# Two transformer layers: pooling mixer, sliding-window attention, gated feed-forward blocks

A Trainium2 kernel in Tile, and a series of changes to it. Each change is traced through the code, then its result is given.

The kernel carries 512 tokens of width 1024, as four 128-row blocks in `x`, through a windowed pooling mixer and a feed-forward block, then through attention with sinks and a second feed-forward block. Most float32 operands are split into a rounded `F32R` part and its remainder, and `mm3` adds three PE products of these parts into a PSUM bank. The weights are 95 units: DMAs on `nc.sync` bring most of them into two `raw` buffers, and ScalarE, VectorE and GpSimd split them into slots a few units ahead of PE. The down projection forms sums of weight and activation quarters so that seven block products replace eight, in `pass1` and `pass2`. PE, ScalarE, VectorE and GpSimd each keep the order of the code through `tc.manual_schedule(engines=ORDERED)`; data dependences and the release of tile slots order the engines against each other.

## The inputs

The reference program's inputs, by name, type and shape:

~~~text
x: float32 [1, 512, 1024]
positions: int32 [1, 512]
mix_pre_g: float32 [2, 1024]
mix_post_g: float32 [2, 1024]
pool_w: float32 [1, 4, 256, 256]
pool_scale: float32 [1, 1024]
kv_norm_g: float32 [1024]
w_kv: float32 [1024, 512]
w_q: float32 [1, 1024, 1024]
w_o: float32 [1, 1024, 1024]
sinks: float32 [1, 16]
ffn_pre_g: float32 [2, 1024]
ffn_post_g: float32 [2, 1024]
ffn_w_in: float32 [2, 1024, 5632]
ffn_conv_w: float32 [2, 3, 5632]
ffn_conv_b: float32 [2, 5632]
ffn_w_out: float32 [2, 2816, 1024]
~~~

## The kernel

This version passes the check below.

~~~python
import math
from contextlib import ExitStack
import numpy as np
import concourse.bass as bass
import concourse.tile as tile
from concourse import mybir
F32 = mybir.dt.float32
F32R = mybir.dt.float32r
I32 = mybir.dt.int32
AF = mybir.ActivationFunctionType
ALU = mybir.AluOpType
PSUM = bass.MemoryType.PSUM
P = 128
S = 512
D = 1024
NB = S // P
KC = D // P
FF = 2816
NF = FF // P
NH = 16
NKV = 4
HD = 64
WINDOWS = (2, 4, 8, 16)
EPS = 1e-6
SCALE = 1.0 / math.sqrt(HD)
NEG = -1e30
THETA = 10000.0
NP = NF // 2
U_POOL = 0
U_IN = (1, 53)
U_D1 = (23, 75)
U_D2 = (34, 86)
U_D3 = (37, 89)
U_K, U_V, U_Q, U_O = 43, 44, 45, 49
N_UNITS = 95
N_SLOTS = 3
W_OUT = (23, 66)
W_SHIFT = -9
C_ID = 0
C_GAIN = 128
C_LATE = C_GAIN + 24
C_MASK = C_LATE
C_FREQ = C_MASK + 256
C_CONV = C_FREQ + 32
C_END = C_CONV + 2 * 44 * 4
EDGE = max(WINDOWS)
TWO_PI = 2.0 * math.pi
MAGIC = 12582912.0
def _pieces(v, bits, n):
    out = []
    for _ in range(n - 1):
        q = 2.0 ** (math.floor(math.log2(v)) + 1 - bits)
        c = math.floor(v / q) * q
        out.append(c)
        v -= c
    out.append(float(np.float32(v)))
    return out
def build(nc, tc, ctx, a, out):
    ctx_mix = ExitStack()
    pw = ctx.enter_context(tc.tile_pool(name="pw", bufs=N_SLOTS))
    pc = ctx.enter_context(tc.tile_pool(name="pc", bufs=1))
    ps = ctx.enter_context(tc.tile_pool(name="ps", bufs=8, space=PSUM))
    pd = ctx.enter_context(tc.tile_pool(name="pd", bufs=1, space=bass.MemoryType.DRAM))
    def bank(name):
        return ps.tile([P, 512], F32, tag="ps", name=name)
    warm = pc.tile([P, P], F32, tag="t4", name="warm", bufs=3)
    nc.vector.memset(warm, 1.0)
    row = pc.tile([P, D], F32, tag="bc", name="row", bufs=2)
    nc.vector.memset(row, 0.0)
    nc.sync.dma_start(row[0:1], a["pool_scale"])
    x = [pc.tile([P, D], F32, tag="x", name=f"x{b}", bufs=4) for b in range(NB)]
    def new_xT(name):
        h = pc.tile([P, NB, KC, P], F32R, tag="xTh", name=f"xTh_{name}")
        l = pc.tile([P, NB, KC, P], F32R, tag="xTl", name=f"xTl_{name}")
        return h, l
    xT = new_xT("f0")
    for h in range(2):
        nc.sync.dma_start(x[0][:, h * 512 : (h + 1) * 512], a["x"][0][:, h * 512 : (h + 1) * 512])
    cst = pc.tile([P, C_FREQ], F32, tag="cst", name="cst")
    nc.sync.dma_start(cst[:, :C_LATE], a["cst"][:, :C_LATE])
    ident = cst[:, C_ID : C_ID + P]
    mask = cst[:, C_MASK : C_MASK + 256]
    def gain_col(which, kc):
        o = C_GAIN + which * KC + kc
        return cst[:, o : o + 1]
    convs = {}
    def load_conv(l):
        convs[l] = pc.tile([P, 44 * 4], F32, tag="conv", name=f"conv{l}")
        o = C_CONV + l * 44 * 4
        nc.sync.dma_start(convs[l], a["cst"][:, o : o + 44 * 4])
    def conv_col(l, ch, k):
        o = ch * 4 + k
        return convs[l][:, o : o + 1]
    mhalf = pc.tile([P, 1], F32, tag="mhalf", name="mhalf")
    nc.gpsimd.memset(mhalf, -0.5)
    raws, slots, homes = {}, {}, {}
    def dram(name, n, dt=F32):
        return pd.tile([P, n], dt, tag=name, name=name)
    sums = [[dram(f"t{l}_{p}", 1536) for p in range(NP)] for l in range(2)]
    sums4 = [[dram(f"t4_{l}_{m}", 2048) for m in range(3)] for l in range(2)]
    ready = {i: [dram(f"{n}{i}", 2048) for n in ("hi", "lo")] for i in (U_K, U_V, U_Q, U_Q + 1)}
    def source(i):
        for l in range(2):
            if U_D1[l] <= i < U_D2[l]:
                p = i - U_D1[l]
                return 2048, [(0, a["ws"][W_OUT[l] + p][:, 0:512]), (512, sums[l][p][:, :])]
            if U_D2[l] <= i < U_D3[l]:
                m = i - U_D2[l]
                n = min(NP - 4 * m, 4) * 512
                return n, [(0, sums4[l][m][:, 0:n])]
            if U_D3[l] <= i < U_D3[l] + 6:
                m = i - U_D3[l]
                q = range(2 * m, min(2 * m + 2, NP))
                return len(q) * 1024, [((p % 2) * 1024, a["ws"][W_OUT[l] + p][:, 1024:2048]) for p in q]
        return 2048, [(0, a["ws"][i if i < U_D1[0] else i + W_SHIFT])]
    def load(i):
        if i in raws or i in ready or i >= N_UNITS:
            return
        r = pw.tile([P, 2048], F32, tag="raw", name=f"raw{i}", bufs=2)
        for o, src in source(i)[1]:
            nc.sync.dma_start(r[:, o : o + src.shape[1]], src)
        raws[i] = r
    def new_slot(i):
        pool, t = homes.get(i, (pw, ""))
        return tuple(pool.tile([P, 2048], F32R, tag=n + t, name=f"{n}{i}") for n in ("wh", "wl"))
    def prepare(i, h):
        r = pc.tile([P, 1024], F32, tag="t4", name=f"r{i}_{h}", bufs=3)
        hi = pc.tile([P, 1024], F32R, tag="t4", name=f"h{i}_{h}", bufs=3)
        s = slice(h * 1024, (h + 1) * 1024)
        nc.sync.dma_start(r, a["ws"][i + W_SHIFT][:, s])
        for k in range(4):
            c = slice(k * 256, (k + 1) * 256)
            g = gain_col(1 if i >= U_Q else 2, h * 4 + k)
            nc.scalar.activation(hi[:, c], r[:, c], AF.Identity, scale=g)
            nc.vector.scalar_tensor_tensor(r[:, c].bitcast(F32R), r[:, c], g, hi[:, c].bitcast(F32), ALU.mult, ALU.subtract)
        nc.sync.dma_start(ready[i][0][:, s], hi.bitcast(F32))
        nc.sync.dma_start(ready[i][1][:, s], r)
    def scale(i, q):
        load(i)
        o = C_GAIN + (1 if i >= U_Q else 2) * KC + 2 * q
        r3 = raws[i][:, q * 512 : (q + 1) * 512].rearrange("p (k c) -> p k c", k=2)
        nc.gpsimd.tensor_tensor(r3, r3, cst[:, o : o + 2].unsqueeze(2).to_broadcast([P, 2, 256]), ALU.mult)
    deferred = []
    def piece(i, q, low=None, defer=False):
        if q == 0:
            load(i)
            slots[i] = new_slot(i)
        s = slice(q * 512, (q + 1) * 512)
        r, hi, lo = raws[i][:, s], slots[i][0][:, s], slots[i][1][:, s]
        nc.scalar.copy(hi, r)
        def rest():
            (low or nc.vector).tensor_tensor(lo, r, hi.bitcast(F32), ALU.subtract)
            if q == 3:
                for k in (1, 2):
                    load(i + k)
        if defer:
            deferred.append(rest)
        else:
            rest()
    def split(i):
        if i in slots or i >= N_UNITS:
            return
        if i in ready:
            slots[i] = new_slot(i)
            for t, src in zip(slots[i], ready[i]):
                nc.sync.dma_start(t.bitcast(F32), src)
            for k in (1, 2):
                load(i + k)
            return
        load(i)
        r = raws[i]
        if U_K <= i < U_O:
            for q in range(4):
                scale(i, q)
            for q in range(4):
                piece(i, q)
            return
        hi, lo = new_slot(i)
        n = source(i)[0]
        w = min(n, 1024) if n != 1536 else 768
        for o in range(0, n, w):
            s = slice(o, o + w)
            nc.scalar.copy(hi[:, s], r[:, s])
            nc.vector.tensor_tensor(lo[:, s], r[:, s], hi[:, s].bitcast(F32), ALU.subtract)
        slots[i] = (hi, lo)
        for k in (1, 2):
            load(i + k)
    def ahead(i, n=N_SLOTS):
        for k in range(i, i + n):
            split(k)
    def bcast_row(ap, name):
        t = pc.tile([P, D], F32, tag="bc", name=name, bufs=2)
        nc.sync.dma_start(t, ap.partition_broadcast(P))
        return t
    def rstd_of(src, junk, name):
        ss = pc.tile([P, 4], F32, tag="ss", name=f"ss_{name}", bufs=6)
        for h in range(2):
            nc.scalar.activation(junk[:, h * 512 : (h + 1) * 512], src[h], AF.Square, scale=1.0 / math.sqrt(D),
                                 accum_out=ss[:, h : h + 1])
            if h == 0:
                add_eps(ss, 0)
        return rstd_end(ss)
    def add_eps(ss, h):
        nc.gpsimd.tensor_scalar(ss[:, h : h + 1], ss[:, h : h + 1], EPS, None, ALU.add)
    def rstd_end(ss):
        nc.gpsimd.tensor_tensor(ss[:, 2:3], ss[:, 0:1], ss[:, 1:2], ALU.add)
        nc.gpsimd.tensor_tensor(ss[:, 3:4], ss[:, 2:3], mhalf, ALU.pow)
        return ss[:, 3:4]
    def halves(t):
        return [t[:, h * 512 : (h + 1) * 512] for h in range(2)]
    def post_norm(b, acc, grow, name):
        t = pc.tile([P, D], F32, tag="t4", name=f"pt_{name}{b}", bufs=3)
        r = rstd_of(acc, t, f"p_{name}{b}")
        gs, ts_, xs = halves(grow), halves(t), halves(x[b])
        for h in range(2):
            nc.vector.tensor_tensor(ts_[h], acc[h], gs[h], ALU.mult)
        for h in range(2):
            nc.vector.scalar_tensor_tensor(xs[h], ts_[h], r, xs[h], ALU.mult, ALU.add)
    xna, xnr = {}, {}
    def pre_a(b):
        xna[b] = pc.tile([P, D], F32, tag="t4", name=f"xn_a{b}", bufs=3)
        xnr[b] = rstd_of(halves(x[b]), xna[b], f"n_a{b}")
    def pre_b(b):
        for h in range(2):
            nc.scalar.activation(halves(xna[b])[h], halves(x[b])[h], AF.Identity, scale=xnr[b])
    def pre_norm(b, grow, name):
        xn = pc.tile([P, D], F32, tag="t4", name=f"xn_{name}{b}", bufs=3)
        r = rstd_of(halves(x[b]), xn, f"n_{name}{b}")
        for h in range(2):
            o, i = halves(xn)[h], halves(x[b])[h]
            nc.vector.scalar_tensor_tensor(o, i, r, halves(grow)[h], ALU.mult, ALU.mult)
        return xn
    def transpose_in(b, xn, xT, name):
        for h in range(2):
            pt = bank(f"tr_{name}{b}{h}")
            for k in range(4):
                kc = h * 4 + k
                nc.tensor.transpose(pt[:, k * P : (k + 1) * P], xn[:, kc * P : (kc + 1) * P], ident)
            hi = xT[0][:, b, h * 4 : (h + 1) * 4, :].rearrange("p k t -> p (k t)")
            lo = xT[1][:, b, h * 4 : (h + 1) * 4, :].rearrange("p k t -> p (k t)")
            nc.scalar.copy(hi, pt)
            nc.vector.tensor_tensor(lo, pt, hi.bitcast(F32), ALU.subtract)
    def mm3(acc, ah, al, bh, bl, first, last):
        nc.tensor.matmul(acc, ah, bh, start=first, stop=False)
        nc.tensor.matmul(acc, ah, bl, start=False, stop=False)
        nc.tensor.matmul(acc, al, bh, start=False, stop=last)
    pm = ctx_mix.enter_context(tc.tile_pool(name="mix", bufs=1, reuse_waits="tile"))
    band = pm.tile([P, 4, 2 * P + EDGE], F32, tag="band", name="band")
    nc.sync.dma_start(band[:, :, P + EDGE :], a["band"][:, :, P + EDGE :])
    nc.sync.dma_start(x[1], a["x"][1])
    nc.sync.dma_start(band[:, :, : P + EDGE], a["band"][:, :, : P + EDGE])
    load(U_POOL)
    nc.sync.dma_start(x[2], a["x"][2])
    nc.sync.dma_start(x[3], a["x"][3])
    post_row = bcast_row(a["mix_post_g"][0], "mpost0")
    load(U_IN[0])
    pre_row = bcast_row(a["ffn_pre_g"][0], "fpre0")
    load(U_IN[0] + 1)
    nc.sync.dma_start(cst[:, C_LATE:C_FREQ], a["cst"][:, C_LATE:C_FREQ])
    load_conv(0)
    scale_row = [bank(f"scale_row{h}") for h in range(2)]
    scratch = bank("scratch")
    def keep_busy(n):
        for _ in range(n):
            nc.tensor.matmul(scratch[:, :P], warm, warm, start=True, stop=True)
    keep_busy(13)
    wp = pm.tile([P, 8, 256], F32, tag="wp", name="wp")
    xns, xnf = {}, {}
    def mix_norm(b):
        xm = pm.tile([P, D], F32, tag="xm", name=f"xm{b}", bufs=NB)
        r = rstd_of(halves(x[b]), xm, f"m{b}")
        for h in range(2):
            nc.vector.tensor_scalar(halves(xm)[h], halves(x[b])[h], r, None, ALU.mult)
        xns[b] = xm
    parts = [pm.tile([P, D], F32R, tag=f"row{i}", name=f"row{i}") for i in range(2)]
    one = pm.tile([P, P], F32R, tag="one", name="one")
    def mix_row():
        nc.vector.tensor_copy(one, warm)
        nc.scalar.copy(parts[0], row)
        nc.vector.tensor_tensor(parts[1], row, parts[0].bitcast(F32), ALU.subtract)
    def mix_weights():
        for h in range(2):
            for i in range(2):
                nc.tensor.matmul(scale_row[h], one, parts[i][:, h * 512 : (h + 1) * 512], start=i == 0, stop=i == 1)
        pr = raws[U_POOL]
        for c in range(8):
            g = c // 2
            nc.vector.scalar_tensor_tensor(wp[:, c, :], pr[:, c * 256 : (c + 1) * 256], gain_col(0, c),
                                           scale_row[g // 2][:, (g % 2) * 256 : (g % 2 + 1) * 256], ALU.mult, ALU.mult)
    def mix_pool(b):
        d = pm.tile([P, D], F32, tag="d", name=f"d{b}", bufs=2)
        for h in range(2):
            pd = bank(f"pd{b}{h}")
            for k in range(4):
                c = h * 4 + k
                g = c // 2
                cs = slice(c * P, (c + 1) * P)
                o = pd[:, k * P : (k + 1) * P]
                if b == 0:
                    nc.tensor.matmul(o, xns[b][:, cs], band[:, g, P + EDGE :], start=True, stop=True)
                else:
                    nc.tensor.matmul(o, xns[b][:, cs], band[:, g, :P], start=True, stop=False)
                    nc.tensor.matmul(o[:, :EDGE], xns[b - 1][:, cs], band[:, g, P : P + EDGE], start=False, stop=True)
            nc.scalar.copy(d[:, h * 512 : (h + 1) * 512], pd)
        return d
    def mix_map(b, d):
        acc = [bank(f"my{b}{h}") for h in range(2)]
        for g in range(4):
            o = acc[g // 2][:, (g % 2) * 256 : (g % 2) * 256 + 256]
            for k in range(2):
                c = g * 2 + k
                nc.tensor.matmul(o, d[:, c * P : (c + 1) * P], wp[:, c, :], start=k == 0, stop=k == 1)
        return acc
    def mix_post(b, acc):
        post_norm(b, acc, post_row, "m0")
    def mix_pre(b):
        xnf[b] = pre_norm(b, pre_row, "f0")
    def mix_T(b):
        transpose_in(b, xnf[b], xT, "f0")
    def low(i, q):
        piece(i, q, nc.gpsimd)
    u0, u1 = U_IN[0], U_IN[0] + 1
    mix_norm(0)
    mix_row()
    mix_norm(1)
    d0 = mix_pool(0)
    mix_weights()
    mix_norm(2)
    d1 = mix_pool(1)
    mix_norm(3)
    acc0 = mix_map(0, d0)
    mix_post(0, acc0)
    acc1 = mix_map(1, d1)
    low(u0, 0)
    mix_pre(0)
    low(u0, 1)
    mix_post(1, acc1)
    d2 = mix_pool(2)
    low(u0, 2)
    mix_T(0)
    mix_pre(1)
    low(u0, 3)
    acc2 = mix_map(2, d2)
    low(u1, 0)
    mix_post(2, acc2)
    d3 = mix_pool(3)
    mix_T(1)
    low(u1, 1)
    mix_pre(2)
    low(u1, 2)
    acc3 = mix_map(3, d3)
    mix_post(3, acc3)
    low(u1, 3)
    mix_pre(3)
    def start0():
        yield 0, (0, 2)
        mix_T(2)
        yield 1, (0, 2), (0,)
        mix_T(3)
        ctx_mix.close()
        yield 1, (0, 2), (1,)
        ahead(U_IN[0])
        rope_tables()
        yield 0, (2, 4)
        yield 1, (2, 4)
    sin_t = pc.tile([P, NB, 32], F32, tag="sin", name="sin_t")
    cos_t = pc.tile([P, NB, 32], F32, tag="cos", name="cos_t")
    def rope_tables():
        small = pc.tile([P, 32 + 2 * NB], F32, tag="t4", name="freq", bufs=3)
        freq, posf, posi = small[:, :32], small[:, 32 : 32 + NB], small[:, 32 + NB :].bitcast(I32)
        nc.sync.dma_start(posi, a["pos"])
        nc.vector.tensor_copy(posf, posi)
        rp = pc.tile([P, 4, NB, 32], F32, tag="t4", name="rope_tmp", bufs=3)
        ang, n, nh, r = (rp[:, i] for i in range(4))
        nc.sync.dma_start(freq, a["cst"][:, C_FREQ:C_CONV])
        for b in range(NB):
            nc.vector.tensor_scalar(ang[:, b, :], freq, posf[:, b : b + 1], None, ALU.mult)
        nc.vector.tensor_scalar(n, ang, 1.0 / TWO_PI, MAGIC, ALU.mult, ALU.add)
        nc.vector.tensor_scalar(n, n, MAGIC, None, ALU.subtract)
        nc.vector.tensor_scalar(nh, n, 2.0 ** -11, MAGIC, ALU.mult, ALU.add)
        nc.vector.tensor_scalar(nh, nh, MAGIC, 2.0 ** 11, ALU.subtract, ALU.mult)
        nc.vector.tensor_tensor(n, n, nh, ALU.subtract)
        pieces = _pieces(TWO_PI, 11, 4)
        src = ang
        for c in pieces:
            nc.vector.scalar_tensor_tensor(r, nh, -c, src, ALU.mult, ALU.add)
            src = r
        for c in pieces:
            nc.vector.scalar_tensor_tensor(r, n, -c, r, ALU.mult, ALU.add)
        pi_f = 3.1415925
        nc.vector.tensor_scalar(r, r, pi_f, -pi_f, ALU.min, ALU.max)
        nc.scalar.activation(sin_t, r, AF.Sin)
        nc.vector.scalar_tensor_tensor(ang, r, -1.0, r, ALU.mult, ALU.max)
        nc.vector.tensor_scalar(ang, ang, -1.0, math.pi / 2, ALU.mult, ALU.add)
        nc.scalar.activation(cos_t, ang, AF.Sin)
    def up(l, xT, j, accs, blks, sides=(0, 1)):
        hi, lo = slots[U_IN[l] + j]
        hi4 = hi.rearrange("p (k s c) -> p k s c", k=KC, s=2)
        lo4 = lo.rearrange("p (k s c) -> p k s c", k=KC, s=2)
        if j not in accs:
            accs[j] = [bank(f"u{l}_{j}_{s}") for s in range(2)]
        b0, b1 = blks
        for s in sides:
            o = accs[j][s][:, b0 * P : b1 * P].rearrange("p (b t) -> p b t", t=P)
            for k in range(KC):
                mm3(o, hi4[:, k, s, :], lo4[:, k, s, :],
                    xT[0][:, b0:b1, k, :], xT[1][:, b0:b1, k, :], k == 0, k == KC - 1)
    def ffn_start(l, xT, parts):
        accs = {}
        for j, *part in parts:
            up(l, xT, j, accs, *part)
        return accs
    def ffn(l, xT, accs, post_row):
        with tc.tile_pool(name=f"ffn{l}", bufs=1, reuse_waits="tile") as pf:
            G2 = pf.tile([P, NP, 3, 256], F32, tag="G2", name=f"G2_{l}")
            with tc.tile_pool(name=f"ffn{l}a", bufs=1, reuse_waits="tile") as p1:
                first(l, xT, accs, p1, G2)
                X = pass1(l)
            with tc.tile_pool(name=f"ffn{l}b", bufs=1, reuse_waits="tile") as p2:
                pass2(l, p2, G2, X, post_row)
    g_parts, G1s = {}, {}
    def first(l, xT, accs, p1, G2):
        G1 = G1s[l] = p1.tile([P, NP * 768 + 256], F32, tag="G1", name=f"G1_{l}")
        def w4(name, dt=F32):
            return p1.tile([P, 1024], dt, tag="w4", name=name, bufs=5)
        def conv(t, u, ch):
            nc.scalar.activation(t, u, AF.Identity, bias=conv_col(l, ch, 3), scale=conv_col(l, ch, 2))
            nc.vector.scalar_tensor_tensor(t[:, 1:], u[:, : S - 1], conv_col(l, ch, 1), t[:, 1:], ALU.mult, ALU.add)
            nc.vector.scalar_tensor_tensor(t[:, 2:], u[:, : S - 2], conv_col(l, ch, 0), t[:, 2:], ALU.mult, ALU.add)
        def act(j):
            p, odd = divmod(j, 2)
            t = w4(f"t_{l}_{j}")
            tg, tv = halves(t)
            conv(tg, accs[j][0], j)
            nc.scalar.activation(tg, tg, AF.Gelu_apprx_tanh)
            conv(tv, accs[j][1], NF + j)
            o = p * 768 + 512
            if odd:
                g, tg, tv = G2[:, p, 0:3:2, :], *(v.rearrange("p (h t) -> p h t", h=2) for v in (tg, tv))
            else:
                g = G1[:, o : o + 512]
            nc.vector.tensor_tensor(g, tg, tv, ALU.mult)
        def g_sums(p):
            o = p * 768
            s2, a11, s1 = (G1[:, o + k * 256 : o + (k + 1) * 256] for k in (1, 2, 3))
            nc.gpsimd.tensor_tensor(s1, s1, G2[:, p, 2, :], ALU.add)
            nc.gpsimd.tensor_tensor(s2, s1, a11, ALU.subtract)
            nc.gpsimd.tensor_tensor(G2[:, p, 1, :], G2[:, p, 0, :], s2, ALU.subtract)
        def w_sums(p):
            q = [w4(f"q{l}_{p}_{i}") for i in range(2)]
            for i in range(2):
                nc.sync.dma_start(q[i], a["ws"][W_OUT[l] + p][:, i * 1024 : (i + 1) * 1024])
            (b11, b12), (b21, b22) = halves(q[0]), halves(q[1])
            nc.gpsimd.tensor_tensor(b22, b22, b12, ALU.subtract)
            nc.gpsimd.tensor_tensor(b12, b12, b11, ALU.subtract)
            nc.gpsimd.tensor_tensor(b11, b11, b22, ALU.add)
            nc.gpsimd.tensor_tensor(b21, b21, b11, ALU.subtract)
            nc.sync.dma_start(sums[l][p][:, 0:1024], q[0])
            nc.sync.dma_start(sums[l][p][:, 1024:1536], b22)
            nc.sync.dma_start(sums4[l][p // 4][:, (p % 4) * 512 : (p % 4 + 1) * 512], b21)
        def split1(p):
            o = p * 768
            nc.vector.tensor_tensor(G1[:, o : o + 256], G2[:, p, 2, :], G1[:, o + 256 : o + 512], ALU.subtract)
            h, lo = w4(f"gh_{l}_{p}", F32R), w4(f"gl_{l}_{p}", F32R)
            nc.scalar.copy(h, G1[:, o : o + 1024])
            nc.vector.tensor_tensor(lo, G1[:, o : o + 1024], h.bitcast(F32), ALU.subtract)
            g_parts[l, 1, p] = (h, lo)
        g_parts[l, 1] = split1
        for j in range(NF):
            if j >= len(accs):
                up(l, xT, j, accs, (0, NB))
            if j % 2 == 0:
                w_sums(j // 2)
            if j >= NF - 2:
                split1(j - (NF - 2))
            act(j)
            if l == 0 and 3 <= j < 11:
                prepare((U_K, U_V, U_Q, U_Q + 1)[(j - 3) // 2], (j - 3) % 2)
            if j % 2:
                g_sums(j // 2)
            ahead(U_IN[l] + j)
    def product(unit, w, g, go, acc, is_, start, stop):
        hi, lo = slots[unit]
        ws = slice(w, w + 512)
        for i in is_:
            gs = slice(go + i * P, go + (i + 1) * P)
            mm3(acc[i], g[0][:, gs], g[1][:, gs], hi[:, ws], lo[:, ws], start, stop)
    def pass1(l):
        split1 = g_parts[l, 1]
        X = {q: [bank(f"dn{l}_{q}_{i}") for i in range(2)] for q in (1, 6, 5, 7)}
        of = {1: (0, 512), 6: (512, 256), 5: (1024, 768), 7: (1536, 0)}
        NT = 2
        def make(q, p):
            w, go = of[q]
            product(U_D1[l] + p, w, g_parts[l, 1, p], go, X[q], (0, 1), p == 0, p == NP - 1)
        for p in range(NP - NT):
            split1(p + 2)
            for q in of:
                make(q, p)
            ahead(U_D1[l] + p)
        for q in of:
            for p in range(NP - NT, NP):
                make(q, p)
        return X
    def pass2(l, p2, G2, X, post_row):
        Z12 = pc.tile([P, D], F32, tag="bc", name=f"Z12_{l}", bufs=2)
        Z11 = pc.tile([P, D], F32, tag="t4", name=f"Z11_{l}", bufs=3)
        Z2 = pc.tile([P, 4 * D], F32, tag="xTh", name=f"Z2_{l}")
        gx = pc.tile([P, 4 * D], F32R, tag="xTl", name=f"gx_{l}")
        Z = {"11": halves(Z11), "12": halves(Z12), "21": halves(Z2[:, 0:D]), "22": halves(Z2[:, D : 2 * D])}
        gains = halves(post_row)
        G = {}
        def split2(n, m):
            k = min(4 if n == 2 else 2, NP - (4 if n == 2 else 2) * m)
            if n == 2 and m < 2:
                h, lo = (gx[:, (2 * m + c) * 1024 : (2 * m + c + 1) * 1024] for c in range(2))
            else:
                h, lo = (p2.tile([P, 1024], F32R, tag="g", name=f"{c}{n}_{l}_{m}", bufs=5) for c in ("gh", "gl"))
            if n == 2:
                g = G2[:, 4 * m : 4 * m + k, 2, :]
                o = [t[:, : k * 256].rearrange("p (k t) -> p k t", t=256) for t in (h, lo)]
            else:
                g = G2[:, 2 * m : 2 * m + k, 0:2, :].rearrange("p k q t -> p k (q t)")
                o = [t[:, : k * 512].rearrange("p (k t) -> p k t", t=512) for t in (h, lo)]
            nc.scalar.copy(o[0], g)
            nc.vector.tensor_tensor(o[1], g, o[0].bitcast(F32), ALU.subtract)
            G[n, m] = (h, lo)
        homes[U_D2[l] + 1] = homes[U_D3[l] + 2] = homes[U_D3[l] + 5] = (p2, "x")
        homes[U_D3[l]] = homes[U_D3[l] + 4] = (p2, "y")
        for t in ("whx", "wlx"):
            p2.tile([P, 2048], F32R, tag=t, name=f"first_{t}{l}")
        todo = [(2, 0), (2, 1), (2, 2), *((3, m) for m in range(6))]
        def soon(k):
            if k < len(todo):
                n, m = todo[k]
                split((U_D2 if n == 2 else U_D3)[l] + m)
                split2(n, m)
            elif k < len(todo) + 2 and l == 0:
                split(U_K + k - len(todo))
        def add(z, i, q):
            nc.vector.tensor_tensor(Z[z][i], Z[z][i], X[q][i], ALU.add)
        soon(0)
        for i in range(2):
            nc.scalar.copy(Z["11"][i], X[1][i])
            nc.vector.tensor_tensor(Z["21"][i], Z["11"][i], X[6][i], ALU.add)
        soon(1)
        for i in range(2):
            nc.vector.tensor_tensor(Z["12"][i], Z["21"][i], X[5][i], ALU.add)
        for q in (4, 2, 3):
            X[q] = [bank(f"dn{l}_{q}_{i}") for i in range(2)]
        ss, rs = {}, {}
        def square(z, i, q):
            b, h = i + (2 if z[0] == "2" else 0), int(z[1]) - 1
            first = b not in ss
            if first:
                ss[b] = pc.tile([P, 4], F32, tag="ss", name=f"ss_p_f{l}{b}", bufs=6)
            nc.scalar.activation(X[q][i], Z[z][i], AF.Square, scale=1.0 / math.sqrt(D), accum_out=ss[b][:, h : h + 1])
            if first:
                add_eps(ss[b], h)
        def gain(z, i):
            nc.vector.tensor_tensor(Z[z][i], Z[z][i], gains[int(z[1]) - 1], ALU.mult)
        def update(b):
            r = rstd_end(ss[b])
            for h in range(2):
                xs = halves(x[b])[h]
                nc.vector.scalar_tensor_tensor(xs, Z[f"{b // 2 + 1}{h + 1}"][b % 2], r, xs, ALU.mult, ALU.add)
                if l == 1:
                    nc.sync.dma_start(out[b][:, h * 512 : (h + 1) * 512], xs)
        def then(f, b):
            if l == 0:
                f(b)
        for m in range(3):
            for p in range(4 * m, min(4 * m + 4, NP)):
                product(U_D2[l] + m, (p % 4) * 512, G[2, m], (p % 4) * 256, X[4], (0, 1), p == 0, p == NP - 1)
            soon(m + 2)
            if m < 2:
                nc.vector.tensor_tensor(Z["22"][m], Z["12"][m], X[7][m], ALU.add)
                add("21", m, 7)
                square("22", m, 7)
        of = {3: (512, 256), 2: (0, 0)}
        def make(q, p, is_):
            w, go = of[q]
            o = p % 2
            product(U_D3[l] + p // 2, o * 1024 + w, G[3, p // 2], o * 512 + go, X[q], is_, p == 0, p == NP - 1)
        NT = 3
        for p in range(NP - NT):
            for q in of:
                make(q, p, (0, 1))
            if p == 0:
                for i in range(2):
                    add("21", i, 4)
                    square("21", i, 4)
                for i in range(2):
                    gain("22", i)
                    gain("21", i)
            if p == 1:
                update(2)
                then(pre_a, 2)
            if p == 2:
                update(3)
                then(pre_a, 3)
            if p == 3:
                then(pre_b, 2)
            if p == 4:
                then(pre_b, 3)
                then(to_attention, 2)
            if p == 6:
                then(to_attention, 3)
            if p % 2:
                soon(p // 2 + 5)
        for k in (9, 10):
            soon(k)
        for i in range(2):
            for q in of:
                for p in range(NP - NT, NP):
                    make(q, p, (i,))
        add("12", 0, 3)
        square("12", 0, 3)
        add("11", 0, 2)
        square("11", 0, 2)
        gain("12", 0)
        gain("11", 0)
        add("12", 1, 3)
        square("12", 1, 3)
        update(0)
        then(pre_a, 0)
        gain("12", 1)
        add("11", 1, 2)
        square("11", 1, 2)
        gain("11", 1)
        then(pre_b, 0)
        update(1)
        then(pre_a, 1)
        then(pre_b, 1)
    accs = ffn_start(0, xT, start0())
    post_row = bcast_row(a["ffn_post_g"][0], "fpost0")
    nxt = {}
    def to_attention(b):
        if "xT" not in nxt:
            nxt["xT"] = new_xT("a")
        transpose_in(b, xna[b], nxt["xT"], "a")
    ffn(0, xT, accs, post_row)
    load_conv(1)
    xTa = nxt["xT"]
    with tc.tile_pool(name="att", bufs=1, reuse_waits="tile") as pa:
        kT = [pa.tile([P, NKV, S], F32R, tag=f"kT{i}", name=f"kT{i}") for i in range(2)]
        V = [pa.tile([P, NB, 256], F32R, tag=f"V{i}", name=f"V{i}") for i in range(2)]
        sink = pa.tile([P, NH], F32, tag="sink", name="sink")
        nc.sync.dma_start(sink, a["sinks"][0].partition_broadcast(P))
        nsink = pa.tile([P, NH], F32, tag="nsink", name="nsink")
        nc.gpsimd.tensor_scalar(nsink, sink, -1.0, None, ALU.mult)
        tab = pa.tile([P, 1], F32, tag="tab", name="tab")
        pa.tile([P, 88], F32, tag="space1", name="space1")
        def proj(u, b, name):
            hi, lo = slots[u]
            hi3 = hi.rearrange("p (k c) -> p k c", k=KC)
            lo3 = lo.rearrange("p (k c) -> p k c", k=KC)
            acc = bank(name)
            for k in range(KC):
                mm3(acc[:, 0:256], xTa[0][:, b, k, :], xTa[1][:, b, k, :], hi3[:, k, :], lo3[:, k, :], k == 0, k == KC - 1)
            return acc
        def rotate(acc, b, name):
            q4 = acc[:, 0:256].rearrange("p (h s c) -> p h s c", h=4, s=2)
            A = pa.tile([P, 4, 2, 32], F32, tag="rA", name=f"rA_{name}", bufs=2)
            B = pa.tile([P, 4, 2, 32], F32, tag="rB", name=f"rB_{name}", bufs=2)
            q8 = acc[:, 0:256].rearrange("p (h c) -> p h c", c=32)
            cb = cos_t[:, b, :].unsqueeze(1).to_broadcast([P, 8, 32])
            sb = sin_t[:, b, :].unsqueeze(1).to_broadcast([P, 8, 32])
            nc.vector.tensor_tensor(A.rearrange("p h s c -> p (h s) c"), q8, cb, ALU.mult)
            nc.vector.tensor_tensor(B.rearrange("p h s c -> p (h s) c"), q8, sb, ALU.mult)
            nc.gpsimd.tensor_tensor(A[:, :, 0, :], A[:, :, 0, :], B[:, :, 1, :], ALU.subtract)
            nc.gpsimd.tensor_tensor(A[:, :, 1, :], A[:, :, 1, :], B[:, :, 0, :], ALU.add)
            return A.rearrange("p h s c -> p h (s c)")
        def k_block(b):
            R = rotate(proj(U_K, b, f"kp{b}"), b, f"k{b}")
            st = pa.tile([P, 4, 2, HD], F32, tag="st", name=f"kst{b}", bufs=3)
            nc.scalar.copy(st, R.unsqueeze(2).to_broadcast([P, 4, 2, HD]))
            return st
        def k_T(b, st):
            pt = bank(f"kt{b}")
            for h in range(4):
                nc.tensor.transpose(pt[:, h * P : (h + 1) * P], st[:, h, :, :].rearrange("p s c -> p (s c)"), ident)
            hi, lo = (kT[i][:, :, b * P : (b + 1) * P] for i in range(2))
            pv = pt.rearrange("p (h t) -> p h t", h=4)
            nc.scalar.copy(hi, pv)
            nc.vector.tensor_tensor(lo, pv, hi.bitcast(F32), ALU.subtract)
        def v_block(b):
            acc = proj(U_V, b, f"vp{b}")
            nc.scalar.copy(V[0][:, b, :], acc[:, 0:256])
            nc.vector.tensor_tensor(V[1][:, b, :], acc[:, 0:256], V[0][:, b, :].bitcast(F32), ALU.subtract)
        def q_proj(g, b):
            return proj(U_Q + g, b, f"qp{g}{b}")
        def q_parts(g, b, R):
            st = pa.tile([P, 4, 2, HD], F32R, tag="st", name=f"qst{g}{b}", bufs=3)
            nc.scalar.copy(st[:, :, 0, :], R)
            return st
        def q_low(st, R):
            nc.gpsimd.tensor_tensor(st[:, :, 1, :], R, st[:, :, 0, :].bitcast(F32), ALU.subtract)
        def q_T(g, b, st):
            pt = bank(f"qt{g}{b}")
            for h in range(4):
                nc.tensor.transpose(pt[:, h * P : (h + 1) * P],
                                    st[:, h, :, :].rearrange("p s c -> p (s c)").bitcast(F32), ident)
            qT = pa.tile([P, 512], F32R, tag="qT", name=f"qT{g}{b}", bufs=2)
            nc.scalar.copy(qT, pt)
            return qT
        def scores(g, b, qT, between):
            nk = 1 if b == 0 else 2
            w = nk * P
            ks = slice((b + 1 - nk) * P, (b + 1) * P)
            mk_ = mask[:, 256 - w :]
            Pt = pc.tile([P, 4, 256], F32, tag="t4", name=f"P{g}{b}", bufs=3)
            st = pa.tile([P, 3, 4], F32, tag="stat", name=f"stat{g}{b}", bufs=3)
            nm, dn, ex = st[:, 0, :], st[:, 1, :], st[:, 2, :]
            sps = [bank(f"s{g}{b}{hp}") for hp in range(2)]
            for hp in range(2):
                sp = sps[hp]
                for i in range(2):
                    h = hp * 2 + i
                    o = sp[:, i * 256 : i * 256 + w]
                    q = qT[:, h * P : (h + 1) * P]
                    nc.tensor.matmul(o, q, kT[0][:, g, ks], start=True, stop=False)
                    nc.tensor.matmul(o, q, kT[1][:, g, ks], start=False, stop=True)
            for hp in range(2):
                sp = sps[hp]
                if hp == 1:
                    between()
                for i in range(2):
                    h = hp * 2 + i
                    hh = g * 4 + h
                    nc.vector.tensor_tensor_reduce(
                        out=Pt[:, h, 0:w], in0=sp[:, i * 256 : i * 256 + w], in1=mk_, scale=-SCALE,
                        scalar=nsink[:, hh : hh + 1], op0=ALU.add, op1=ALU.min, accum_out=nm[:, h : h + 1])
                    nc.scalar.activation(Pt[:, h, 0:w], Pt[:, h, 0:w], AF.Exp, bias=nm[:, h : h + 1],
                                         scale=-1.0, accum_out=dn[:, h : h + 1])
            nc.gpsimd.tensor_tensor(ex, nm, sink[:, g * 4 : g * 4 + 4], ALU.add)
            return Pt, st, w
        def sink_exp(st):
            nc.scalar.activation(st[:, 2, :], st[:, 2, :], AF.Exp)
        def add_sink(st):
            nc.gpsimd.tensor_tensor(st[:, 1, :], st[:, 1, :], st[:, 2, :], ALU.add)
        def normalise(Pt, st, w):
            dn = st[:, 1, :]
            nc.vector.reciprocal(dn, dn)
            for h in range(4):
                eng = nc.gpsimd if h == 3 else nc.vector
                eng.tensor_scalar(Pt[:, h, 0:w], Pt[:, h, 0:w], dn[:, h : h + 1], None, ALU.mult)
        def p_T(g, b, Pt):
            nk = 1 if b == 0 else 2
            res = []
            for i in range(nk):
                pt = bank(f"pT{g}{b}{i}")
                for h in range(4):
                    nc.tensor.transpose(pt[:, h * P : (h + 1) * P], Pt[:, h, i * P : (i + 1) * P], ident)
                hi = pa.tile([P, 512], F32R, tag="PTh", name=f"PTh{g}{b}{i}", bufs=4)
                lo = pa.tile([P, 512], F32R, tag="PTl", name=f"PTl{g}{b}{i}", bufs=4)
                nc.scalar.copy(hi, pt)
                nc.vector.tensor_tensor(lo, pt, hi.bitcast(F32), ALU.subtract)
                res.append((hi, lo))
            return res
        o32 = {}
        def pv(g, b, PT):
            nk = len(PT)
            acc = bank(f"pv{g}{b}")
            cs = slice((g // 2) * P, (g // 2 + 1) * P)
            for i in range(nk):
                kb = b + 1 - nk + i
                mm3(acc, V[0][:, kb, cs], V[1][:, kb, cs], PT[i][0], PT[i][1], i == 0, i == nk - 1)
            key = (g // 2, b)
            if key not in o32:
                o32[key] = pa.tile([P, 512], F32, tag="o32", name=f"o32_{g // 2}{b}", bufs=8)
            rs = slice((g % 2) * HD, (g % 2 + 1) * HD)
            nc.scalar.copy(o32[key][rs], acc[rs])
        kst = {}
        homes[U_Q + 1] = homes[U_O + 2] = (pa, "c")
        kst[2] = k_block(2)
        kst[3] = k_block(3)
        v_block(2)
        k_T(2, kst[2])
        to_attention(0)
        v_block(3)
        k_T(3, kst[3])
        to_attention(1)
        split(U_Q)
        nc.scalar.activation(tab, mhalf, AF.Exp)
        kst[0] = k_block(0)
        v_block(0)
        split(U_Q + 1)
        kst[1] = k_block(1)
        v_block(1)
        acc, xnf = {}, {}
        def o_split(pair, b):
            t = o32[pair, b]
            if pair:
                hi, lo = (pa.tile([P, 512], F32R, tag=n, name=f"{n}o{b}", bufs=4) for n in ("PTh", "PTl"))
            else:
                hl = pc.tile([P, D], F32R, tag="bc", name=f"o_parts{b}", bufs=2)
                hi, lo = halves(hl)
            nc.scalar.copy(hi, t)
            nc.vector.tensor_tensor(lo, t, hi.bitcast(F32), ALU.subtract)
            return hi, lo
        def o_proj(pair, b, o, hs=(0, 1)):
            hi, lo = o
            for h in hs:
                if pair == 0:
                    acc.setdefault(b, []).append(bank(f"op{b}{h}"))
                for i in range(4):
                    wh, wl = slots[U_O + pair * 2 + i // 2]
                    ns = slice((i % 2) * 1024 + h * 512, (i % 2) * 1024 + (h + 1) * 512)
                    mm3(acc[b][h], hi[:, i * P : (i + 1) * P], lo[:, i * P : (i + 1) * P], wh[:, ns], wl[:, ns],
                        pair == 0 and i == 0, pair == 1 and i == 3)
        steps = [(g, b) for g in range(NKV) for b in range(NB)]
        rot, qst, qTs, Ps, PTs = {}, {}, {}, {}, {}
        n_s = len(steps)
        todo = [[(U_Q + 2 + i // 4, i % 4)] for i in range(8)]
        todo += [[(U_O + i // 2, i % 2 * 2), (U_O + i // 2, i % 2 * 2 + 1)] for i in range(8)]
        fill = {n_s - 1: (1, 1), n_s: (2, 0), n_s + 1: (2, 1)}
        fill_late = {n_s - 3: [(0, 0), (0, 1)], n_s - 2: [(1, 0)], n_s + 2: [(3, 0), (3, 1)]}
        early = {n_s - 6: 0, n_s - 5: 1, n_s - 2: 2, n_s: 3}
        os = {}
        def q_rot(i):
            g, b = steps[i]
            return rotate(rot[i], b, f"q{g}{b}")
        pa.tile([P, 80], F32, tag="space2", name="space2")
        rot[0] = q_proj(*steps[0])
        R = q_rot(0)
        qst[0] = q_parts(*steps[0], R)
        q_low(qst[0], R)
        rot[1] = q_proj(*steps[1])
        R = q_rot(1)
        qst[1] = q_parts(*steps[1], R)
        q_low(qst[1], R)
        rot[2] = q_proj(*steps[2])
        qTs[0] = q_T(*steps[0], qst[0])
        k_T(0, kst[0])
        k_T(1, kst[1])
        scale(*todo[0][0])
        for i in range(n_s + 3):
            if i + 2 < n_s:
                R = q_rot(i + 2)
            if i < n_s:
                for k, t in enumerate(todo[i]):
                    piece(*t, nc.gpsimd if k and i < n_s - 3 else nc.vector, defer=True)
                def between():
                    if i + 1 < n_s:
                        qTs[i + 1] = q_T(*steps[i + 1], qst[i + 1])
                    if i + 2 < n_s:
                        qst[i + 2] = q_parts(*steps[i + 2], R)
                Ps[i] = scores(*steps[i], qTs[i], between)
            if 0 <= i - 1 < n_s:
                add_sink(Ps[i - 1][1])
            if i + 1 < n_s and todo[i + 1][0][0] < U_O:
                scale(*todo[i + 1][0])
            if i + 2 < n_s:
                q_low(qst[i + 2], R)
            if 0 <= i - 1 < n_s:
                normalise(*Ps[i - 1])
            if i < n_s:
                deferred.pop(0)()
            if 0 <= i - 2 < n_s:
                PTs[i - 2] = p_T(*steps[i - 2], Ps[i - 2][0])
            if i < n_s:
                sink_exp(Ps[i][1])
            if i in early:
                os[0, early[i]] = o_split(0, early[i])
            if i in fill:
                o_proj(0, fill[i][0], os[0, fill[i][0]], (fill[i][1],))
            if 0 <= i - 3 < n_s:
                pv(*steps[i - 3], PTs[i - 3])
            if i + 3 < n_s:
                rot[i + 3] = q_proj(*steps[i + 3])
            for b, h in fill_late.get(i, ()):
                o_proj(0, b, os[0, b], (h,))
            while deferred:
                deferred.pop(0)()
        post_row = bcast_row(a["mix_post_g"][1], "mpost1")
        pre_row = bcast_row(a["ffn_pre_g"][1], "fpre1")
        xT = new_xT("f1")
        for b in range(NB):
            os[1, b] = o_split(1, b)
        u0, u1 = U_IN[1], U_IN[1] + 1
        for b in range(NB):
            u = (u0, u1)[b // 2]
            o_proj(1, b, os[1, b])
            post_norm(b, acc[b], post_row, "m1")
            low(u, b % 2 * 2)
            if b > 0:
                transpose_in(b - 1, xnf[b - 1], xT, "f1")
            xnf[b] = pre_norm(b, pre_row, "f1")
            low(u, b % 2 * 2 + 1)
    def start1():
        transpose_in(2, xnf[2], xT, "f1")
        yield 0, (0, 2)
        transpose_in(3, xnf[3], xT, "f1")
        ahead(U_IN[1])
        yield 1, (0, 2)
        yield 0, (2, 4)
        yield 1, (2, 4)
    post_row = bcast_row(a["ffn_post_g"][1], "fpost1")
    accs = ffn_start(1, xT, start1())
    ffn(1, xT, accs, post_row)
def _band():
    s = np.arange(P)[:, None]
    t = np.arange(P)[None, :]
    out = []
    for w in WINDOWS:
        inside = (s <= t) & (s > t - w)
        diag = np.where(inside, 1.0 / w, 0.0) - (s == t)
        sub = np.where(s - P > t - w, 1.0 / w, 0.0)
        first = np.where(inside, 1.0 / np.minimum(t + 1, w), 0.0) - (s == t)
        out.append(np.concatenate([diag, sub[:, :EDGE], first], axis=1))
    return np.stack(out, axis=1).astype(np.float32)
def _constants():
    qi = np.arange(P)[:, None]
    kj = np.arange(2 * P)[None, :]
    rel = P + qi - kj
    mask = np.where((rel >= 0) & (rel < P), 0.0, NEG).astype(np.float32)
    freq = np.float32(1.0) / np.power(np.float32(THETA), np.arange(0, HD, 2, dtype=np.float32) / np.float32(HD))
    freq = np.broadcast_to(freq.astype(np.float32), (P, HD // 2))
    return np.eye(P, dtype=np.float32), mask, freq
def _layout(i):
    def cols(v):
        return v.reshape(KC, P).T
    conv = np.concatenate([i["ffn_conv_w"], i["ffn_conv_b"][:, None]], axis=1)
    conv = conv.reshape(2, 4, 2 * NF, P).transpose(3, 0, 2, 1).reshape(P, -1)
    ident, mask, freq = _constants()
    gains = [cols(i["mix_pre_g"][0]), cols(i["mix_pre_g"][1]), cols(i["kv_norm_g"])]
    cst = np.concatenate([ident] + gains + [mask, freq, conv], axis=1)
    def w_in(l):
        return i["ffn_w_in"][l].reshape(KC, P, 2, NF, P).transpose(3, 1, 0, 2, 4).reshape(NF, P, 2048)
    def w_out(l):
        return i["ffn_w_out"][l].reshape(NF // 2, 2, P, D).transpose(0, 2, 1, 3).reshape(NF // 2, P, 2048)
    def rows(w):
        return w.reshape(KC, P, -1, 256).transpose(2, 1, 0, 3).reshape(-1, P, 2048)
    w_o = i["w_o"][0].reshape(2, 2, 4, HD, D).transpose(0, 2, 1, 3, 4).reshape(4, 2, P, D)
    w_o = w_o.transpose(0, 2, 1, 3).reshape(4, P, 2048)
    pool = i["pool_w"][0].reshape(8, P, 256).transpose(1, 0, 2).reshape(1, P, 2048)
    ws = np.concatenate([pool, w_in(0), w_out(0), rows(i["w_kv"]), rows(i["w_q"][0]), w_o, w_in(1), w_out(1)])
    return {
        "x": i["x"].reshape(NB, P, D),
        "pos": i["positions"].reshape(NB, P).T,
        "cst": cst,
        "band": _band(),
        "ws": ws,
        "pool_scale": i["pool_scale"],
        "mix_post_g": i["mix_post_g"],
        "ffn_pre_g": i["ffn_pre_g"],
        "ffn_post_g": i["ffn_post_g"],
        "sinks": i["sinks"],
    }
ORDERED = {mybir.EngineType.PE, mybir.EngineType.Activation, mybir.EngineType.DVE, mybir.EngineType.Pool}
def kernel(**inputs):
    import concourse.bacc as bacc
    from concourse.bass_utils import run_bass_kernel_spmd
    nc = bacc.Bacc("TRN2", target_bir_lowering=False, num_devices=1, dynamic_dma_scratch_size=1024)
    arrays, aps = {}, {}
    for name, v in _layout({k: np.asarray(v) for k, v in inputs.items()}).items():
        v = np.ascontiguousarray(v)
        arrays[f"in_{name}_dram"] = v
        aps[name] = nc.dram_tensor(f"in_{name}_dram", v.shape, mybir.dt.from_np(v.dtype), kind="ExternalInput").ap()
    out = nc.dram_tensor("out_0_dram", (NB, P, D), F32, kind="ExternalOutput").ap()
    with tile.TileContext(nc, schedule_with_timeline_sim=True) as tc:
        with ExitStack() as ctx, tc.manual_schedule(engines=ORDERED):
            build(nc, tc, ctx, aps, out)
    r = run_bass_kernel_spmd(nc, [arrays], core_ids=[0])
    return np.asarray(r.results[0]["out_0_dram"]).reshape(1, S, D)
~~~

## The check

Each version is built for the chip and then run in the instruction-level simulator with its race detector on. The run must end, and the outputs must be finite and agree with the reference within bounds. A version can fail by a data race (a PSUM bank conflict among them), a semaphore race, a deadlock, NaN or inf, wrong values, a read of memory that it has not written, or a refusal by the build. The simulator fills memory that was never written with NaN and refuses most reads of bytes that still belong to an earlier tile. Tile gives a tile its slot at its first write; tiles of one tag take their slots in the order in which the code first writes them, while other ready work may be reordered; a deadlock over slots is found when the kernel is built.

## Change 1, to the kernel above

~~~diff
--- before.py
+++ after.py
@@ -133,8 +133,8 @@
             g = gain_col(1 if i >= U_Q else 2, h * 4 + k)
             nc.scalar.activation(hi[:, c], r[:, c], AF.Identity, scale=g)
             nc.vector.scalar_tensor_tensor(r[:, c].bitcast(F32R), r[:, c], g, hi[:, c].bitcast(F32), ALU.mult, ALU.subtract)
-        nc.sync.dma_start(ready[i][0][:, s], hi.bitcast(F32))
-        nc.sync.dma_start(ready[i][1][:, s], r)
+        nc.sync.dma_start(ready[i][0][:, s], hi)
+        nc.sync.dma_start(ready[i][1][:, s], r.bitcast(F32R))
     def scale(i, q):
         load(i)
         o = C_GAIN + (1 if i >= U_Q else 2) * KC + 2 * q
~~~

In prepare, the two stores into ready now pass hi as F32R and r bitcast to F32R, while the DRAM tiles stay F32. Two things are to be checked: whether nc.sync can carry an F32R source into an F32 destination without a cast, and whether every byte of hi and r that is stored has been written by the activation and scalar_tensor_tensor before it.

`hi` is declared `F32R`, and `dram(name, n, dt=F32)` makes both tiles of `ready[i]` `F32`. `nc.sync.dma_start(ready[i][0][:, s], hi)` therefore names float32r as source and float32 as destination. The Trainium skill's page "DMA: Bandwidth & Descriptors" counts a transfer whose source dtype differs from its destination dtype as a cast, ties casts to the GpSimd queue and says the build enforces this. `nc.sync` is the SP queue, so this store is not allowed. Both types are four bytes wide, but the rule goes by the declared types.

The bytes themselves are in order. Four trips of 256 columns write all 1024 columns of `hi` on ScalarE and of `r` on VectorE, and both stores stand after that loop and depend on it.

The line for `r` has the same fault, since `r.bitcast(F32R)` also goes into an `F32` tile. `first` calls `prepare` at `l == 0`, `j == 3`, and the store of `hi` is the earlier of the two lines, so the build stops there.

Verdict: the build refuses it.

Result: the version was refused by the build.

~~~text
ValueError: only gpsimd can initiate dmas that cast (dtypes that differ, or float32r to float32r), but attempted to cast in_=AP(tensor=Tile(name='h43_0_912', shape=VecI64([128, 1024]), dtype=dt.float32r, base_partition=0, manual_sbuf_range=None, manual_base_name=None, donated_from=None), offset=0, ap=[[1024, 128], [1, 1024]], const_val=None, runtime_checks=(), dep_tracking_offset=None) to out=AP(tensor=Tile(name='hi43_113', shape=VecI64([128, 2048]), dtype=dt.float32, base_partition=0, manual_sbuf_range=None, manual_base_name=None, donated_from=None), offset=0, ap=[[2048, 128], [1, 1024]], const_val=None, runtime_checks=(), dep_tracking_offset=None)
  line 642, in build: ffn(0, xT, accs, post_row)
  line 417, in ffn: first(l, xT, accs, p1, G2)
  line 478, in first: prepare((U_K, U_V, U_Q, U_Q + 1)[(j - 3) // 2], (j - 3) % 2)
[cut]
~~~

## Change 2, to the kernel above

~~~diff
--- before.py
+++ after.py
@@ -197,12 +197,9 @@
         for h in range(2):
             nc.scalar.activation(junk[:, h * 512 : (h + 1) * 512], src[h], AF.Square, scale=1.0 / math.sqrt(D),
                                  accum_out=ss[:, h : h + 1])
-            if h == 0:
-                add_eps(ss, 0)
         return rstd_end(ss)
-    def add_eps(ss, h):
-        nc.gpsimd.tensor_scalar(ss[:, h : h + 1], ss[:, h : h + 1], EPS, None, ALU.add)
     def rstd_end(ss):
+        nc.gpsimd.tensor_scalar(ss[:, 0:1], ss[:, 0:1], EPS, None, ALU.add)
         nc.gpsimd.tensor_tensor(ss[:, 2:3], ss[:, 0:1], ss[:, 1:2], ALU.add)
         nc.gpsimd.tensor_tensor(ss[:, 3:4], ss[:, 2:3], mhalf, ALU.pow)
         return ss[:, 3:4]
@@ -504,18 +501,13 @@
         return X
     def pass2(l, p2, G2, X, post_row):
         Z12 = pc.tile([P, D], F32, tag="bc", name=f"Z12_{l}", bufs=2)
-        Z11 = pc.tile([P, D], F32, tag="t4", name=f"Z11_{l}", bufs=3)
-        Z2 = pc.tile([P, 4 * D], F32, tag="xTh", name=f"Z2_{l}")
-        gx = pc.tile([P, 4 * D], F32R, tag="xTl", name=f"gx_{l}")
-        Z = {"11": halves(Z11), "12": halves(Z12), "21": halves(Z2[:, 0:D]), "22": halves(Z2[:, D : 2 * D])}
+        zz = pc.tile([P, 4 * D], F32, tag="xTh", name=f"Z_{l}")
+        Z = {"11": halves(zz[:, 0:D]), "12": halves(Z12), "21": halves(zz[:, D : 2 * D]), "22": halves(zz[:, 2 * D : 3 * D])}
         gains = halves(post_row)
         G = {}
         def split2(n, m):
             k = min(4 if n == 2 else 2, NP - (4 if n == 2 else 2) * m)
-            if n == 2 and m < 2:
-                h, lo = (gx[:, (2 * m + c) * 1024 : (2 * m + c + 1) * 1024] for c in range(2))
-            else:
-                h, lo = (p2.tile([P, 1024], F32R, tag="g", name=f"{c}{n}_{l}_{m}", bufs=5) for c in ("gh", "gl"))
+            h, lo = (p2.tile([P, 1024], F32R, tag="g", name=f"{c}{n}_{l}_{m}", bufs=5) for c in ("gh", "gl"))
             if n == 2:
                 g = G2[:, 4 * m : 4 * m + k, 2, :]
                 o = [t[:, : k * 256].rearrange("p (k t) -> p k t", t=256) for t in (h, lo)]
@@ -527,8 +519,6 @@
             G[n, m] = (h, lo)
         homes[U_D2[l] + 1] = homes[U_D3[l] + 2] = homes[U_D3[l] + 5] = (p2, "x")
         homes[U_D3[l]] = homes[U_D3[l] + 4] = (p2, "y")
-        for t in ("whx", "wlx"):
-            p2.tile([P, 2048], F32R, tag=t, name=f"first_{t}{l}")
         todo = [(2, 0), (2, 1), (2, 2), *((3, m) for m in range(6))]
         def soon(k):
             if k < len(todo):
@@ -551,12 +541,9 @@
         ss, rs = {}, {}
         def square(z, i, q):
             b, h = i + (2 if z[0] == "2" else 0), int(z[1]) - 1
-            first = b not in ss
-            if first:
+            if b not in ss:
                 ss[b] = pc.tile([P, 4], F32, tag="ss", name=f"ss_p_f{l}{b}", bufs=6)
             nc.scalar.activation(X[q][i], Z[z][i], AF.Square, scale=1.0 / math.sqrt(D), accum_out=ss[b][:, h : h + 1])
-            if first:
-                add_eps(ss[b], h)
         def gain(z, i):
             nc.vector.tensor_tensor(Z[z][i], Z[z][i], gains[int(z[1]) - 1], ALU.mult)
         def update(b):
@@ -577,6 +564,7 @@
                 nc.vector.tensor_tensor(Z["22"][m], Z["12"][m], X[7][m], ALU.add)
                 add("21", m, 7)
                 square("22", m, 7)
+        soon(5)
         of = {3: (512, 256), 2: (0, 0)}
         def make(q, p, is_):
             w, go = of[q]
@@ -607,8 +595,8 @@
             if p == 6:
                 then(to_attention, 3)
             if p % 2:
-                soon(p // 2 + 5)
-        for k in (9, 10):
+                soon(p // 2 + 6)
+        for k in (10, 11):
             soon(k)
         for i in range(2):
             for q in of:
~~~

The change adds EPS in rstd_end, puts Z11 with Z2 in one xTh tile zz, drops gx and the first_ tiles, and shifts the soon calls one step earlier. Two things are to be checked: whether zz gives up the xTh slot before to_attention first writes nxt["xT"], and whether the five "g" slots free up in an order each engine's instruction order allows.

`zz` has tag "xTh", for which `pc` keeps one slot. Its columns 0 to D are `Z["11"]`, still used by `add("11", 0, 2)`, `square("11", 0, 2)` and `update(0)`, all after the loop `for p in range(NP - NT)`. `to_attention(2)` stands inside that loop, at `p == 4`, where `nc.scalar.copy(hi, pt)` is the first write of `nxt["xT"][0]`, also "xTh".

The copy waits for the one slot, and `zz` holds it. Its release needs `square("11", 0, 2)`, an ACT instruction; `ORDERED` keeps ACT in code order, so the square waits behind the copy. The circle is closed. DVE stands too: its subtraction into `lo` reads `hi`, and `add("11", 0, 2)` comes after it.

The "g" slots make no circle. At `soon(5)` the pairs (3, 0), (3, 1) and one tile of (3, 2) fill five; the next tile waits for `make` at `p` 0 and 1. `soon(6)` and `soon(7)` wait likewise for `p` 2, 3 and 4, 5, whose operands are written earlier. The "xTh" circle deadlocks the kernel.

Verdict: it deadlocks.

Result: the version deadlocked.

~~~text
DeadlockException: Deadlock detected!
Tile raw48_3465 (needed by I-3466, InstDMACopy from kernel.py::121) is waiting for a slot of tag 'raw' of pool 'pw' (bufs=2); all of that tag's slots are held by raw42_2987, raw47_3398.
Tile xTh_a_3055 (needed by I-3062, InstTensorCopy from kernel.py::238) is waiting for a slot of tag 'xTh' of pool 'pc' (bufs=1); all of that tag's slots are held by Z_0_2773.
If the tiles on a line above must be live at the same time, raise bufs= for their tag or give some of them another tag.
  line 950, in kernel: with tile.TileContext(nc, schedule_with_timeline_sim=True) as tc:
~~~

## Change 3, to the kernel above

~~~diff
--- before.py
+++ after.py
@@ -197,12 +197,9 @@
         for h in range(2):
             nc.scalar.activation(junk[:, h * 512 : (h + 1) * 512], src[h], AF.Square, scale=1.0 / math.sqrt(D),
                                  accum_out=ss[:, h : h + 1])
-            if h == 0:
-                add_eps(ss, 0)
         return rstd_end(ss)
-    def add_eps(ss, h):
-        nc.gpsimd.tensor_scalar(ss[:, h : h + 1], ss[:, h : h + 1], EPS, None, ALU.add)
     def rstd_end(ss):
+        nc.gpsimd.tensor_scalar(ss[:, 0:1], ss[:, 0:1], EPS, None, ALU.add)
         nc.gpsimd.tensor_tensor(ss[:, 2:3], ss[:, 0:1], ss[:, 1:2], ALU.add)
         nc.gpsimd.tensor_tensor(ss[:, 3:4], ss[:, 2:3], mhalf, ALU.pow)
         return ss[:, 3:4]
@@ -506,16 +503,12 @@
         Z12 = pc.tile([P, D], F32, tag="bc", name=f"Z12_{l}", bufs=2)
         Z11 = pc.tile([P, D], F32, tag="t4", name=f"Z11_{l}", bufs=3)
         Z2 = pc.tile([P, 4 * D], F32, tag="xTh", name=f"Z2_{l}")
-        gx = pc.tile([P, 4 * D], F32R, tag="xTl", name=f"gx_{l}")
         Z = {"11": halves(Z11), "12": halves(Z12), "21": halves(Z2[:, 0:D]), "22": halves(Z2[:, D : 2 * D])}
         gains = halves(post_row)
         G = {}
         def split2(n, m):
             k = min(4 if n == 2 else 2, NP - (4 if n == 2 else 2) * m)
-            if n == 2 and m < 2:
-                h, lo = (gx[:, (2 * m + c) * 1024 : (2 * m + c + 1) * 1024] for c in range(2))
-            else:
-                h, lo = (p2.tile([P, 1024], F32R, tag="g", name=f"{c}{n}_{l}_{m}", bufs=5) for c in ("gh", "gl"))
+            h, lo = (p2.tile([P, 1024], F32R, tag="g", name=f"{c}{n}_{l}_{m}", bufs=5) for c in ("gh", "gl"))
             if n == 2:
                 g = G2[:, 4 * m : 4 * m + k, 2, :]
                 o = [t[:, : k * 256].rearrange("p (k t) -> p k t", t=256) for t in (h, lo)]
@@ -527,8 +520,6 @@
             G[n, m] = (h, lo)
         homes[U_D2[l] + 1] = homes[U_D3[l] + 2] = homes[U_D3[l] + 5] = (p2, "x")
         homes[U_D3[l]] = homes[U_D3[l] + 4] = (p2, "y")
-        for t in ("whx", "wlx"):
-            p2.tile([P, 2048], F32R, tag=t, name=f"first_{t}{l}")
         todo = [(2, 0), (2, 1), (2, 2), *((3, m) for m in range(6))]
         def soon(k):
             if k < len(todo):
@@ -551,12 +542,9 @@
         ss, rs = {}, {}
         def square(z, i, q):
             b, h = i + (2 if z[0] == "2" else 0), int(z[1]) - 1
-            first = b not in ss
-            if first:
+            if b not in ss:
                 ss[b] = pc.tile([P, 4], F32, tag="ss", name=f"ss_p_f{l}{b}", bufs=6)
             nc.scalar.activation(X[q][i], Z[z][i], AF.Square, scale=1.0 / math.sqrt(D), accum_out=ss[b][:, h : h + 1])
-            if first:
-                add_eps(ss[b], h)
         def gain(z, i):
             nc.vector.tensor_tensor(Z[z][i], Z[z][i], gains[int(z[1]) - 1], ALU.mult)
         def update(b):
@@ -577,6 +565,7 @@
                 nc.vector.tensor_tensor(Z["22"][m], Z["12"][m], X[7][m], ALU.add)
                 add("21", m, 7)
                 square("22", m, 7)
+        soon(5)
         of = {3: (512, 256), 2: (0, 0)}
         def make(q, p, is_):
             w, go = of[q]
~~~

The change adds EPS in rstd_end, drops gx and the first_ tiles so that split2 always uses tag "g", and adds soon(5) before the make loop. Two things are to be checked: whether the five "g" slots are released without a wait cycle among the ordered engines, and whether make reads a complete G[3, 2] given both calls of soon(5).

Each `split2` call writes `h` on ACT, then `lo` on DVE. Through `soon(4)`, a missing slot waits only for `product` calls printed earlier. At the new `soon(5)`, pairs (3, 0), (3, 1) and the `h` of (3, 2) hold all five slots, so DVE's `lo` waits for `make` at `p` 0 and 1. Those PE products need pair (3, 0), weights split in `soon(3)`, and four banks. `X[1]`, `X[6]` and `X[5]` gave up six before the `m` loop, enough for `X[4]`, `X[3]` and `X[2]`. Nothing there follows `lo` on DVE, so PE runs and frees two slots.

At `p == 1`, `soon(5)` runs again. `split` returns because the unit is in `slots`; `split2` writes a second pair from the same `G2` columns and rebinds `G[3, 2]`. The first pair's last access is its own subtraction, so both its slots return. `make` at `p` 4 and 5 reads the second pair, all 1024 columns. `soon(6)`, `soon(7)` and `soon(8)` follow the last reads of (3, 1), (3, 2) and (3, 3). `EPS` still enters each sum once, and the `first_` tiles, never written, held no slot.

Verdict: it passes the check.

Result: the version passed the check.

## Change 4, to the kernel above

~~~diff
--- before.py
+++ after.py
@@ -163,7 +163,7 @@
         if i in ready:
             slots[i] = new_slot(i)
             for t, src in zip(slots[i], ready[i]):
-                nc.sync.dma_start(t.bitcast(F32), src)
+                nc.sync.dma_start(t, src)
             for k in (1, 2):
                 load(i + k)
             return
~~~

In split, the loads from ready into new slots now name the F32R tile t itself as destination instead of its F32 bitcast. Two things are to be checked: whether nc.sync can move F32 ready data into an F32R destination without a cast, and whether wh and wl then hold exactly the values prepare stored, as mm3 needs.

`new_slot` declares `wh` and `wl` as `F32R`, while `ready[i]` holds `F32` tiles from `dram(name, n, dt=F32)`. `nc.sync.dma_start(t, src)` thus goes from float32 to float32r on the SP queue. The Trainium skill's page "DMA: Bandwidth & Descriptors" states that a float32r destination always casts, that a cast may be issued from GpSimd only, and that this is enforced when the kernel is built. The transfer is not allowed on `nc.sync`.

The stored values are complete. `prepare` wrote the rounded part in `hi` and the remainder through `r[:, c].bitcast(F32R)`, and sent both out as `F32` bits in two halves of 1024 columns. Moved unchanged, these 2048 columns are what `mm3` needs; the declared type of `t` alone is at fault.

`todo` in `pass2` has nine entries that end at unit `U_D3[0] + 5`, which is 42 and not in `ready`. `soon(9)` then calls `split(U_K)` for layer 0, the first unit found in `ready`. The first trip over `slots[i]`, for `wh`, is refused there by the build.

Verdict: the build refuses it.

Result: the version was refused by the build.

~~~text
ValueError: only gpsimd can initiate dmas that cast (dtypes that differ, or float32r to float32r), but attempted to cast in_=AP(tensor=Tile(name='hi43_113', shape=VecI64([128, 2048]), dtype=dt.float32, base_partition=0, manual_sbuf_range=None, manual_base_name=None, donated_from=None), offset=0, ap=[[2048, 128], [1, 2048]], const_val=None, runtime_checks=(), dep_tracking_offset=None) to out=AP(tensor=Tile(name='wh43_3129', shape=VecI64([128, 2048]), dtype=dt.float32r, base_partition=0, manual_sbuf_range=None, manual_base_name=None, donated_from=None), offset=0, ap=[[2048, 128], [1, 2048]], const_val=None, runtime_checks=(), dep_tracking_offset=None)
  line 420, in ffn: pass2(l, p2, G2, X, post_row)
  line 612, in pass2: soon(k)
  line 539, in soon: split(U_K + k - len(todo))
  line 166, in split: nc.sync.dma_start(t, src)
~~~

## Change 5, on top of change 3

~~~diff
--- before.py
+++ after.py
@@ -501,9 +501,8 @@
         return X
     def pass2(l, p2, G2, X, post_row):
         Z12 = pc.tile([P, D], F32, tag="bc", name=f"Z12_{l}", bufs=2)
-        Z11 = pc.tile([P, D], F32, tag="t4", name=f"Z11_{l}", bufs=3)
-        Z2 = pc.tile([P, 4 * D], F32, tag="xTh", name=f"Z2_{l}")
-        Z = {"11": halves(Z11), "12": halves(Z12), "21": halves(Z2[:, 0:D]), "22": halves(Z2[:, D : 2 * D])}
+        zz = pc.tile([P, 4 * D], F32, tag="xTh", name=f"Z_{l}")
+        Z = {"11": halves(zz[:, 0:D]), "12": halves(Z12), "21": halves(zz[:, D : 2 * D]), "22": halves(zz[:, 2 * D : 3 * D])}
         gains = halves(post_row)
         G = {}
         def split2(n, m):
~~~

Z11 leaves tag t4, and its halves join those of Z2 in one xTh tile, zz, which holds "11", "21" and "22". Two things are to be checked: whether the t4 tiles that pre_a allocates still get slots in an order the engines can follow, and whether the last access to zz can precede the first write of nxt["xT"] in to_attention.

Tag "t4" has three slots, and without `Z11` the tiles of `pre_a` are its only users in `pass2`: `xna[2]`, `xna[3]`, `xna[0]`, `xna[1]`, in that order of first write. The fourth needs the slot of `xna[2]`, whose last readers are the PE transposes of `to_attention(2)`, printed before `pre_a(1)`. That order can be followed.

Tag "xTh" has one slot, and `zz` takes it. Its "21" and "22" parts end with `update(2)` at `p == 1` and `update(3)` at `p == 2`. Its "11" part is used by `add("11", 0, 2)`, `square("11", 0, 2)` and `update(1)`, all after the loop over `p`. `to_attention(2)` runs at `p == 4`, and its `nc.scalar.copy(hi, pt)` first writes `nxt["xT"][0]`, also "xTh".

ACT stops at this copy until `zz` is released. The release needs `square("11", 0, 2)`, which `ORDERED` keeps behind the copy on ACT. DVE stops at the subtraction that reads `hi`, with `add("11", 0, 2)` behind it. One slot, one holder, and the holder's end lies behind the waiter: a deadlock.

Verdict: it deadlocks.

Result: the version deadlocked.

~~~text
DeadlockException: Deadlock detected!
Tile raw47_3402 (needed by I-3403, InstDMACopy from kernel.py::121) is waiting for a slot of tag 'raw' of pool 'pw' (bufs=2); all of that tag's slots are held by raw41_2930, raw42_3029.
Tile xTh_a_3049 (needed by I-3056, InstTensorCopy from kernel.py::238) is waiting for a slot of tag 'xTh' of pool 'pc' (bufs=1); all of that tag's slots are held by Z_0_2773.
If the tiles on a line above must be live at the same time, raise bufs= for their tag or give some of them another tag.
  line 950, in kernel: with tile.TileContext(nc, schedule_with_timeline_sim=True) as tc:
~~~
